# Rewrite of the row normalisation as a hand-synchronised three-engine pipeline with 8 MiB tiles, hardware loops and clearing semaphores

A Trainium2 kernel in Tile, reviewed for correctness before it was run.

## The reference

~~~python
import numpy as np
def setup_inputs():
    batch = 256
    channels = 256
    length = 4096
    return {
        "x": np.random.randn(batch, channels, length).astype(np.float32),
        "eps": np.float32(1e-5),
    }
def reference(x: np.ndarray, eps: np.float32) -> np.ndarray:
    mean = np.mean(x, axis=2, keepdims=True)
    var = np.var(x, axis=2, keepdims=True)
    return ((x - mean) / np.sqrt(var + eps)).astype(np.float32)
import numpy as _np_drawn
_drawn = setup_inputs
def setup_inputs():
    _np_drawn.random.seed(60284312)
    return _drawn()
~~~

## The kernel before

This version passed the check below.

~~~python
from contextlib import ExitStack
import concourse.bass as bass
import concourse.tile as tile
from concourse import bass_utils, mybir
from concourse._compat import with_exitstack
@with_exitstack
def kernel_body(
    ctx: ExitStack,
    tc: tile.TileContext,
    x: bass.AP,
    eps: bass.AP,
    out: bass.AP,
):
    nc = tc.nc
    P = 128
    K = 2
    BUFS = 6
    x_flat = x.flatten_outer_dims()
    out_flat = out.flatten_outer_dims()
    n, d = x_flat.shape
    rows_per_tile = P * K
    assert n % rows_per_tile == 0
    ntiles = n // rows_per_tile
    x_t = x_flat.rearrange("(t p k) d -> t p k d", p=P, k=K)
    out_t = out_flat.rearrange("(t p k) d -> t p k d", p=P, k=K)
    BN_FMAX = nc.vector.BN_STATS_FMAX
    nsub = (d + BN_FMAX - 1) // BN_FMAX
    assert d % BN_FMAX == 0
    io = ctx.enter_context(tc.tile_pool(name="io", bufs=BUFS))
    small = ctx.enter_context(tc.tile_pool(name="small", bufs=2 * BUFS))
    singles = ctx.enter_context(tc.tile_pool(name="singles", bufs=1))
    eps_tile = singles.tile([P, 1], mybir.dt.float32)
    nc.vector.memset(eps_tile, eps)
    for i in range(ntiles):
        x_tile = io.tile([P, K, d], mybir.dt.float32)
        nc.sync.dma_start(out=x_tile, in_=x_t[i])
        stats = small.tile([P, K, nsub, 6], mybir.dt.float32)
        mv = small.tile([P, K, 2], mybir.dt.float32)
        rstd = small.tile([P, K], mybir.dt.float32)
        nbias = small.tile([P, K], mybir.dt.float32)
        xr = x_tile.rearrange("p k (s f) -> p k s f", s=nsub)
        for r in range(K):
            for j in range(nsub):
                nc.vector.bn_stats(out=stats[:, r, j, :], in_=xr[:, r, j, :])
            nc.vector.bn_aggr(out=mv[:, r, :], in_=stats[:, r])
        nc.scalar.activation(
            out=rstd,
            in_=mv[:, :, 1],
            func=mybir.ActivationFunctionType.Sqrt,
            bias=eps_tile,
            scale=1.0,
        )
        nc.vector.reciprocal(out=rstd, in_=rstd)
        nc.vector.scalar_tensor_tensor(
            out=nbias,
            in0=mv[:, :, 0],
            scalar=-1.0,
            in1=rstd,
            op0=mybir.AluOpType.mult,
            op1=mybir.AluOpType.mult,
        )
        for r in range(K):
            nc.scalar.activation(
                out=x_tile[:, r, :],
                in_=x_tile[:, r, :],
                func=mybir.ActivationFunctionType.Identity,
                bias=nbias[:, r : r + 1],
                scale=rstd[:, r : r + 1],
            )
        nc.scalar.dma_start(out=out_t[i], in_=x_tile)
_INS = ['x', 'eps']
_OUTS = [((256, 256, 4096), 'float32')]
_NUMBERS = {'eps': 9.999999747378752e-06}
def kernel(**inputs):
    import numpy as _np
    import concourse.bacc as _bacc
    import concourse.tile as _tile
    from concourse import mybir as _mybir
    from concourse.bass_utils import run_bass_kernel_spmd as _run
    nc = _bacc.Bacc("TRN2", target_bir_lowering=False, num_devices=1)
    arrays, args = {}, []
    for name in _INS:
        if name in _NUMBERS:
            args.append(_NUMBERS[name])
            continue
        a = _np.ascontiguousarray(inputs[name])
        if a.dtype.kind in "iu":
            a = a.astype(_np.int64)
        arrays[f"in_{name}_dram"] = a
        args.append(nc.dram_tensor(f"in_{name}_dram", a.shape, _mybir.dt.from_np(a.dtype), kind="ExternalInput").ap())
    for i, (shape, dtype) in enumerate(_OUTS):
        dt = _mybir.dt.from_np(_np.dtype(dtype))
        args.append(nc.dram_tensor(f"out_{i}_dram", shape, dt, kind="ExternalOutput").ap())
    with _tile.TileContext(nc) as tc:
        kernel_body(tc, *args)
    r = _run(nc, [arrays], core_ids=[0])
    got = tuple(r.results[0][f"out_{i}_dram"] for i in range(len(_OUTS)))
    return got[0]
~~~

## The change

The kernel moves from Tile-scheduled `bn_stats` tiles to three 64 KiB-per-partition buffers driven by explicit per-engine programs inside a critical section. The Sync engine streams loads and stores. The Vector engine computes row sums and scales three rows of each full tile, and the Scalar engine computes squared deviations into a PSUM scratch and scales one row. Semaphores are consumed by a wait and a clear, so the same loop body serves every trip. The last tile is split in two to shorten the drain.

~~~diff
--- before.py
+++ after.py
@@ -11,64 +11,155 @@
     eps: bass.AP,
     out: bass.AP,
 ):
     nc = tc.nc
+    fp32 = mybir.dt.float32
+    AX = mybir.AxisListType
+    AF = mybir.ActivationFunctionType
+    ALU = mybir.AluOpType
     P = 128
-    K = 2
-    BUFS = 6
+    K = 4
+    BUFS = 3
+    C = 64
     x_flat = x.flatten_outer_dims()
     out_flat = out.flatten_outer_dims()
     n, d = x_flat.shape
-    rows_per_tile = P * K
-    assert n % rows_per_tile == 0
-    ntiles = n // rows_per_tile
+    assert n % (P * K) == 0 and d % C == 0
+    ntiles = n // (P * K)
     x_t = x_flat.rearrange("(t p k) d -> t p k d", p=P, k=K)
     out_t = out_flat.rearrange("(t p k) d -> t p k d", p=P, k=K)
-    BN_FMAX = nc.vector.BN_STATS_FMAX
-    nsub = (d + BN_FMAX - 1) // BN_FMAX
-    assert d % BN_FMAX == 0
-    io = ctx.enter_context(tc.tile_pool(name="io", bufs=BUFS))
-    small = ctx.enter_context(tc.tile_pool(name="small", bufs=2 * BUFS))
-    singles = ctx.enter_context(tc.tile_pool(name="singles", bufs=1))
-    eps_tile = singles.tile([P, 1], mybir.dt.float32)
-    nc.vector.memset(eps_tile, eps)
-    for i in range(ntiles):
-        x_tile = io.tile([P, K, d], mybir.dt.float32)
-        nc.sync.dma_start(out=x_tile, in_=x_t[i])
-        stats = small.tile([P, K, nsub, 6], mybir.dt.float32)
-        mv = small.tile([P, K, 2], mybir.dt.float32)
-        rstd = small.tile([P, K], mybir.dt.float32)
-        nbias = small.tile([P, K], mybir.dt.float32)
-        xr = x_tile.rearrange("p k (s f) -> p k s f", s=nsub)
-        for r in range(K):
-            for j in range(nsub):
-                nc.vector.bn_stats(out=stats[:, r, j, :], in_=xr[:, r, j, :])
-            nc.vector.bn_aggr(out=mv[:, r, :], in_=stats[:, r])
-        nc.scalar.activation(
-            out=rstd,
-            in_=mv[:, :, 1],
-            func=mybir.ActivationFunctionType.Sqrt,
-            bias=eps_tile,
-            scale=1.0,
-        )
-        nc.vector.reciprocal(out=rstd, in_=rstd)
-        nc.vector.scalar_tensor_tensor(
-            out=nbias,
-            in0=mv[:, :, 0],
-            scalar=-1.0,
-            in1=rstd,
-            op0=mybir.AluOpType.mult,
-            op1=mybir.AluOpType.mult,
-        )
-        for r in range(K):
-            nc.scalar.activation(
-                out=x_tile[:, r, :],
-                in_=x_tile[:, r, :],
-                func=mybir.ActivationFunctionType.Identity,
-                bias=nbias[:, r : r + 1],
-                scale=rstd[:, r : r + 1],
-            )
-        nc.scalar.dma_start(out=out_t[i], in_=x_tile)
+    half = K // 2
+    h0 = n - P * K
+    x_h = x_flat[h0:n, :].rearrange("(h p k) d -> h p k d", p=P, k=half)
+    out_h = out_flat[h0:n, :].rearrange("(h p k) d -> h p k d", p=P, k=half)
+    pool = ctx.enter_context(tc.tile_pool(name="pool", bufs=1))
+    psum = ctx.enter_context(tc.tile_pool(name="psum", bufs=1, space=bass.MemoryType.PSUM))
+    eps_tile = pool.tile([P, 1], fp32)
+    junk = psum.tile([P, d], fp32)
+    X = [pool.tile([P, K, d], fp32, name=f"x{s}") for s in range(BUFS)]
+    part = [pool.tile([P, K, C], fp32, name=f"part{s}") for s in range(BUFS)]
+    nsum, nmean, ss, std, rstd, nbias = (
+        [pool.tile([P, K], fp32, name=f"{name}{s}") for s in range(BUFS)]
+        for name in ("nsum", "nmean", "ss", "std", "rstd", "nbias")
+    )
+    loaded = [nc.alloc_semaphore(f"loaded{s}") for s in range(BUFS)]
+    stored = [nc.alloc_semaphore(f"stored{s}") for s in range(BUFS)]
+    own_v = nc.alloc_semaphore("own_v")
+    own_a = nc.alloc_semaphore("own_a")
+    means = nc.alloc_semaphore("means")
+    stds = nc.alloc_semaphore("stds")
+    scaled = nc.alloc_semaphore("scaled")
+    done = nc.alloc_semaphore("done")
+    ready = nc.alloc_semaphore("ready")
+    sems = loaded + stored + [own_v, own_a, means, stds, scaled, done, ready]
+    def take(engine, sem, count):
+        engine.wait_ge(sem, count)
+        engine.sem_clear(sem)
+    V, A, S = nc.vector, nc.scalar, nc.sync
+    def vector_tile(s, k):
+        x = X[s]
+        own = 0
+        def mine(instruction):
+            nonlocal own
+            own += 1
+            return instruction.then_inc(own_v, 1)
+        take(V, loaded[s], 16)
+        for r in range(k):
+            c = slice(r, r + 1)
+            row = x[:, r, :].rearrange("p (c f) -> p c f", c=C)
+            mine(V.tensor_reduce(out=part[s][:, r, :], in_=row, axis=AX.X, op=ALU.add))
+            V.wait_ge(own_v, own)
+            mine(V.tensor_reduce(out=nsum[s][:, c], in_=part[s][:, r, :], axis=AX.X, op=ALU.add, negate=True))
+            V.wait_ge(own_v, own)
+            V.tensor_scalar_mul(out=nmean[s][:, c], in0=nsum[s][:, c], scalar1=1.0 / d).then_inc(means, 1)
+        for i, c in enumerate((slice(0, k - 1), slice(k - 1, k))):
+            if i == 0:
+                V.wait_ge(stds, 1)
+            else:
+                take(V, stds, 2)
+            mine(V.reciprocal(out=rstd[s][:, c], in_=std[s][:, c]))
+            V.wait_ge(own_v, own)
+            mine(V.tensor_mul(out=nbias[s][:, c], in0=nmean[s][:, c], in1=rstd[s][:, c]))
+            if i == 0:
+                V.wait_ge(own_v, own)
+                V.sem_inc(scaled, 1)
+            else:
+                take(V, own_v, own)
+            for r in range(0, k - 2) if i == 0 else (k - 1,):
+                c = slice(r, r + 1)
+                V.tensor_scalar(
+                    out=x[:, r, :], in0=x[:, r, :], scalar1=rstd[s][:, c], scalar2=nbias[s][:, c],
+                    op0=ALU.mult, op1=ALU.add,
+                ).then_inc(done, 1)
+    def scalar_tile(s, k):
+        x = X[s]
+        for r in range(k):
+            c = slice(r, r + 1)
+            if r == k - 1:
+                A.wait_ge(own_a, k - 1)
+                A.activation(
+                    out=std[s][:, : k - 1], in_=ss[s][:, : k - 1], func=AF.Sqrt, bias=eps_tile, scale=1.0 / d
+                ).then_inc(stds, 1)
+                take(A, means, k)
+            else:
+                A.wait_ge(means, r + 1)
+            A.activation(
+                out=junk, in_=x[:, r, :], func=AF.Square, bias=nmean[s][:, c], scale=1.0, accum_out=ss[s][:, c]
+            ).then_inc(own_a, 1)
+        take(A, own_a, k)
+        c = slice(k - 1, k)
+        A.activation(out=std[s][:, c], in_=ss[s][:, c], func=AF.Sqrt, bias=eps_tile, scale=1.0 / d).then_inc(stds, 1)
+        c = slice(k - 2, k - 1)
+        take(A, scaled, 1)
+        A.activation(
+            out=x[:, k - 2, :], in_=x[:, k - 2, :], func=AF.Identity, bias=nbias[s][:, c], scale=rstd[s][:, c]
+        ).then_inc(done, 1)
+    def store(s, k, dst):
+        take(S, done, k)
+        S.dma_start(out=dst, in_=X[s][:, :k, :]).then_inc(stored[s], 16)
+    def load(s, k, src):
+        take(S, stored[s], 16)
+        S.dma_start(out=X[s][:, :k, :], in_=src).then_inc(loaded[s], 16)
+    rounds = (ntiles - 4) // BUFS
+    tail = [(t % BUFS, K, x_t[t], out_t[t]) for t in range(rounds * BUFS, ntiles - 1)]
+    tail += [((ntiles - 1 + h) % BUFS, half, x_h[h], out_h[h]) for h in range(2)]
+    with tc.tile_critical():
+        with nc.Block() as block:
+            @block.sync
+            def _(sync):
+                for s in range(BUFS):
+                    S.sem_inc(stored[s], 16)
+                load(0, K, x_t[0])
+                load(1, K, x_t[1])
+                with S.Fori(0, rounds * BUFS, BUFS) as i:
+                    for s in range(BUFS):
+                        store(s, K, out_t[bass.ds(i + s, 1)].rearrange("o p k d -> p (o k) d"))
+                        load((s + 2) % BUFS, K, x_t[bass.ds(i + s + 2, 1)].rearrange("o p k d -> p (o k) d"))
+                todo = tail[2:]
+                for t, (s, k, _, dst) in enumerate(tail):
+                    if t == len(tail) - 3:
+                        load(*todo.pop(0)[:3])
+                    store(s, k, dst)
+                    if todo:
+                        load(*todo.pop(0)[:3])
+                for s in range(BUFS):
+                    take(S, stored[s], 16)
+            @block.vector
+            def _(vector):
+                V.memset(eps_tile, eps).then_inc(ready, 1)
+                with V.Fori(0, rounds) as i:
+                    for s in range(BUFS):
+                        vector_tile(s, K)
+                for s, k, _, _ in tail:
+                    vector_tile(s, k)
+            @block.scalar
+            def _(scalar):
+                take(A, ready, 1)
+                with A.Fori(0, rounds) as i:
+                    for s in range(BUFS):
+                        scalar_tile(s, K)
+                for s, k, _, _ in tail:
+                    scalar_tile(s, k)
 _INS = ['x', 'eps']
 _OUTS = [((256, 256, 4096), 'float32')]
 _NUMBERS = {'eps': 9.999999747378752e-06}
 def kernel(**inputs):
~~~

## The check

The check is the build for the chip, then a run in the instruction-level simulator with its race detector on. The run must end, and the outputs must be finite and agree with the reference within bounds. The ways it can end:

A. it passes
B. a data race: two accesses to the same memory (SBUF, PSUM or DRAM) that nothing orders, a PSUM bank conflict among them
C. a semaphore race: a wait that different increments can meet, or an increment or clear that is not ordered with a wait and can change what the wait sees
D. deadlock or hang: instructions wait on each other for ever, whether the build finds the cycle, the simulator stops, or the run times out
E. NaN or inf turns up in an output or on the way
F. wrong values: finite, but they differ from the reference by more than the check allows
G. a read of memory that was never written or still holds another tile's data, or an access out of bounds
H. the build refuses the kernel: no space, an operand or instruction that the hardware rules do not allow, or a check of the builder such as low-precision accumulation
I. the chip stops the program with an error

## The review, before the run

**Trips and indices.** `ntiles` is 128 and `rounds` is 41, so the loop stores tiles 0..122 and loads up to `i + s + 2` = 124. The tail holds tiles 123..126 in slots 0, 1, 2, 0 and two halves in slots 1 and 2. `todo` loads 125, 126, h0 and h1. Each tile is loaded and stored once, and no index passes 127.

**Space.** `X` takes 192 KiB per partition, `part` 3 KiB, and the `[P, K]` tiles under 1 KiB. That fits in about 208 KiB. `junk` is `[128, 4096]` fp32, all 16 KiB of PSUM, and only ScalarE touches it. Consecutive Squares overwrite it in order on one engine, and nobody reads it.

**`loaded[s]`.** VectorE clears it before the work whose `done` increments release the store. The next load into `s` follows that store. Safe.

**`stored[s]`.** It is seeded with 16, cleared on Sync before each load, and refilled only by a later store. The three final takes match the last stores. Safe.

**`own_v`, `own_a`.** Each is raised and cleared by one engine. The counts are 2k+4 and k. Each clear follows a wait for the full count. Safe.

**`means`.** ScalarE clears it in `take(A, means, k)` before its second `stds` increment. VectorE takes `stds` at 2 before the next tile's `means`. Safe.

**`stds`, `scaled`.** ScalarE's next `stds` follows a new `means`, which VectorE issues after its clear. VectorE's next `scaled` follows a new `stds`, which comes after `take(A, scaled, 1)`. Safe.

**Data.**
- V reads `nmean` after `stds`, which implies A's `means` wait.
- Rows 0..k-3 are overwritten after k-1 Squares have finished, and row k-1 after all k.
- `rstd` and `nbias` sit behind `own_v` waits, and row k-2 sits behind `scaled`.
- Sync sees all k row writes through `done`, so the store reads finished rows.

**Numerics.** The code uses sqrt(sum((x-mean)^2)/d + eps), a reciprocal, then x*rstd - mean*rstd. This matches the reference. `accum_out` gives one sum per row, and no unwritten row is read in the half tiles.

**`done`, the least trusted place.** One semaphore serves all tiles: VectorE adds k-1, ScalarE adds 1, and Sync runs `take(S, done, k)`, a wait followed by a clear. The clear for tile t must precede the first increment for tile t+1.

Sync's order is store(t-1), load(t+1), then `take(S, done, k)` for tile t. The load that lets VectorE start tile t+1 is therefore issued before the clear for tile t.

After that, VectorE waits only on `loaded`, `stds` and `own_v`, and ScalarE only on `means`, `own_a` and `scaled`. None of these carries Sync's clear. The first such chain is load(t+2). This exists already at the start: `load(0...)` and `load(1...)` both precede the first store.

So tile 1's `.then_inc(done, 1)` on row 0 is unordered with Sync's wait and clear for tile 0. If it came early, the value could pass 4, the clear would erase it, and the next wait for 4 would never be met.

Timing hides this in the main loop. Four row reductions at about 4.3 us each precede the increment, while Sync normally stands at its wait. The margin is thinner in the tail: `if t == len(tail) - 3` makes Sync wait for the store of tile 125 before it takes `done` for tile 126, with h0 already being loaded. A hang is therefore unlikely, but a detector that checks ordering should report the increment against the clear. A `done[s]` per slot would be ordered through the next load of that slot.

**Build risks.** The merge `"o p k d -> p (o k) d"` over a size-one axis, `negate=True`, and a Square output spanning eight banks all look acceptable.

A 27%, B 4%, C 57%, D 4%, E 0.5%, F 1%, G 1%, H 5%, I 0.5%

Forecast: C

## The result

The version failed with a data race.

~~~text
RaceCondition: Single-core race (core 0)
WRITE(junk_62) without proper synchronization with prior op WRITE(junk_62) which is Activation instruction #1, but this WRITE is only synchronized with Activation instructions through #0.
Prior Instruction I-500 : ACT Activation wait:S[means]>=1 out=[dt.float32@junk_62_set:[[4096, 128], [1, 4096]], dt.float32@ss0_75_set:[[4, 128], [1, 1]]] in=[dt.float32@x0_63_set:[[16384, 128], [1, 4096]], dt.float32@nmean0_72_set:[[4, 128], [1, 1]], 1, 0] func=ActivationFunctionType.Square  update:S[own_a]++1
Current Instruction I-502 : ACT Activation wait:S[means]>=2 out=[dt.float32@junk_62_set:[[4096, 128], [1, 4096]], dt.float32@ss0_75_set+1:[[4, 128], [1, 1]]] in=[dt.float32@x0_63_set+4096:[[16384, 128], [1, 4096]], dt.float32@nmean0_72_set+1:[[4, 128], [1, 1]], 1, 0] func=ActivationFunctionType.Square  update:S[own_a]++1
~~~

## The repair

A later version passed the same check. Against the failing version:

~~~diff
--- before.py
+++ after.py
@@ -48,9 +48,8 @@
     means = nc.alloc_semaphore("means")
     stds = nc.alloc_semaphore("stds")
     scaled = nc.alloc_semaphore("scaled")
-    done = nc.alloc_semaphore("done")
+    done = [nc.alloc_semaphore(f"done{s}") for s in range(BUFS)]
     ready = nc.alloc_semaphore("ready")
-    sems = loaded + stored + [own_v, own_a, means, stds, scaled, done, ready]
     def take(engine, sem, count):
         engine.wait_ge(sem, count)
         engine.sem_clear(sem)
@@ -89,7 +88,7 @@
                 V.tensor_scalar(
                     out=x[:, r, :], in0=x[:, r, :], scalar1=rstd[s][:, c], scalar2=nbias[s][:, c],
                     op0=ALU.mult, op1=ALU.add,
-                ).then_inc(done, 1)
+                ).then_inc(done[s], 1)
     def scalar_tile(s, k):
         x = X[s]
         for r in range(k):
@@ -101,6 +100,8 @@
                 ).then_inc(stds, 1)
                 take(A, means, k)
             else:
+                if r:
+                    A.wait_ge(own_a, r)
                 A.wait_ge(means, r + 1)
             A.activation(
                 out=junk, in_=x[:, r, :], func=AF.Square, bias=nmean[s][:, c], scale=1.0, accum_out=ss[s][:, c]
@@ -112,9 +113,9 @@
         take(A, scaled, 1)
         A.activation(
             out=x[:, k - 2, :], in_=x[:, k - 2, :], func=AF.Identity, bias=nbias[s][:, c], scale=rstd[s][:, c]
-        ).then_inc(done, 1)
+        ).then_inc(done[s], 1)
     def store(s, k, dst):
-        take(S, done, k)
+        take(S, done[s], k)
         S.dma_start(out=dst, in_=X[s][:, :k, :]).then_inc(stored[s], 16)
     def load(s, k, src):
         take(S, stored[s], 16)
~~~

## Which parts matter

Each of these was run through the same check:

- only the part of the repair at lines 104 to 104 (from `A.wait_ge(means, r + 1)`) of the failing version: failed with a semaphore race ("SemaphoreRace: DVE (I-236) increments semaphore 111:done from 0 to 1 but is not ordered after SP (I-107), which cleared it: on hardware the increment may land before that and be discarded.")
- the repair without its part at lines 104 to 104 (from `A.wait_ge(means, r + 1)`) of the failing version: failed with a data race, as before

## Why

**The fault.** In `scalar_tile` every row's Square writes the same scratch: `out=junk`, a `[P, d]` tile that fills PSUM. Each Square raises `own_a` when it completes. The failing version waits on `own_a` in only two places: `A.wait_ge(own_a, k - 1)` when `r == k - 1`, and `take(A, own_a, k)` after the loop. For every other row the only wait is `A.wait_ge(means, r + 1)`.

`means` is raised by VectorE once a row's mean is written. VectorE computes row 1's mean without waiting for any Square of that tile. So `means` at 2 says nothing about whether Square 0 has finished writing `junk`.

Count a full tile, k = 4:
- r = 0 waits for `means` at 1.
- r = 1 waits for `means` at 2, and nothing covers Square 0's write.
- r = 2 waits for `means` at 3, and nothing covers the writes of Squares 0 and 1.
- r = 3 comes after `own_a` at 3, so it is covered.

The message shows the first uncovered pair. I-500 waits `S[means]>=1` and writes column 0 of `ss0`. I-502 waits `S[means]>=2` and writes `ss0_75_set+1`. Both write `junk_62`. The prior write is Activation #1, but the later one is "only synchronized with Activation instructions through #0". Slot 0 holds only full tiles, so these are rows 0 and 1 of a full tile. In the half tiles, k = 2, row 1 already waits on `own_a`, so they lack this fault.

For these two Squares on ScalarE, the detector does not take program order as completion. These engine programs sit in a critical section and carry only the waits written in them.

**The repair.** The lines `if r:` and `A.wait_ge(own_a, r)` make Square r wait until the r earlier Squares have completed. That covers the missing pairs. It is a real completion wait, so it orders the writes and does not merely quiet the report. The repair without these lines still fails with the data race.

**The second fault.** With only these lines, the run fails on another point: DVE "increments semaphore 111:done from 0 to 1 but is not ordered after SP (I-107), which cleared it". One `done` served all tiles. Sync issues the load that lets VectorE start the next tile before it takes `done` for the current one.

`done[s]` per slot cures this. The next increment of `done[s]` needs a new load into slot s. That load follows the store into which Sync's clear of `done[s]` leads. It has no part in the reported data race, but the check does not pass without it.

The removal of the `sems` list is unrelated, since nothing shown uses it.

**Not settled.** The runs do not show whether separate `junk` buffers would also do (not run; one `junk` already fills PSUM).

## On a chip

Wrong values from the `junk` overlap are unlikely on a chip: by the code nobody reads `junk`, and both writers are ScalarE, whose queue the Trainium skill's TensorE page calls strict FIFO, though its ScalarE page also measures back-to-back ACTIVATEs overlapping by about 93 ns. The shared `done` semaphore is the more dangerous defect: by the tool's message the increment may be discarded on hardware, and by the code the remaining increments then fall short of the sum of the takes, so at the latest Sync's last take of `done` waits for a count that never comes. No chip run is shown for either.

## The review in hindsight

The review met the faulty lines and passed them: "Consecutive Squares overwrite it in order on one engine, and nobody reads it." It assumed without checking that issue order on ScalarE orders one Square's write before the next. It then closed `own_a` on its single engine and its counts ("Each clear follows a wait for the full count") without listing which pairs of Squares that semaphore orders.

The code itself gave cause to doubt the assumption. VectorE puts `V.wait_ge(own_v, own)` between its own dependent instructions, and ScalarE waits on `own_a` before each Sqrt that reads `ss`. Writing the waits row by row for k = 4 leaves r = 1 and r = 2 with `means` only, while both write `junk`.

The finding that `done` is unordered was right, though the next wait can still be met by increments of the tile after it, which is already being loaded, so a hang may come later than the review said. The run with only the `own_a` wait fails on a VectorE increment of `done` that is not ordered after Sync's clear, and the per-slot `done[s]` the review suggested is in the repair. The forecast C named a real second fault; the data race was reported before it, and B was given only 4%.

## What to carry to other kernels

When a kernel moves into hand-written engine programs, list every pair of instructions on one engine, ScalarE or VectorE, that write the same bytes, scratch that nobody reads included, and find the completion wait or explicit drain between them. Program order, or a wait on another engine that had not itself waited for the first write, did not count as that wait in the check above. When one semaphore is waited on and cleared once per tile, find the chain that carries the clear to each engine's next increment of that semaphore; one semaphore per buffer slot supplied it here. A kernel can hold both faults, and here each failing run reported one of them.
